# A change to a kernel

A Trainium2 kernel in raw Bass. Each change is traced through the code before it is run; then its result is given, and at the end why.

## The inputs

From the reference program:

~~~python
D_MODEL = 2048
BATCH = 1
SEQ = 512
DEPTH = 1
DEC_BATCH = 8
DEC_SEQ = 4
PAST_LEN = 4096
PAGE_SIZE = 128
HEAD_DIM = 128
N_META = 16
H_ATT = D_MODEL // 256
H_CONV = D_MODEL // 512
H_MLSTM = D_MODEL // 512
D_ATT = H_ATT * HEAD_DIM
D_CONV = H_CONV * HEAD_DIM
D_MLSTM = H_MLSTM * HEAD_DIM
D_MIX = D_ATT + D_CONV + D_MLSTM
CONV_WIDTH = 3
D_FF = 4 * D_MODEL
Q_BLOCK = 128
CHUNK = 128
D_IN = 3 * D_ATT + 3 * D_CONV + 4 * D_MLSTM + 2 * H_MLSTM
ALPHA = (2 * DEPTH) ** 0.25
BETA_INIT = (8 * DEPTH) ** -0.25
SB_SCALE = HEAD_DIM ** -0.5
SB_BIAS_INIT = -6.0
MLSTM_K_SCALE = HEAD_DIM ** -0.5
LN_EPS = 1e-5
RMS_EPS = 1e-6
kernel_name = 'hymba_sb_conv_mlstm_step'
_drawn_inputs = setup_inputs
def setup_inputs(seed: int = 0) -> dict:
    key = jax.random.key(seed)
    ks = jax.random.split(key, 23)
    f32 = jnp.float32
    n_pages = PAST_LEN // PAGE_SIZE
    n_phys = (DEC_BATCH * n_pages * 5) // 4
    def nrm(k, shape, scale=1.0):
        return jax.random.normal(k, shape, f32) * scale
    page_table = jax.random.permutation(ks[4], n_phys)[: DEC_BATCH * n_pages]
    page_table = page_table.reshape(DEC_BATCH, n_pages).astype(jnp.int32)
    return {
        'x_prompt': nrm(ks[0], (BATCH, SEQ, D_MODEL)),
        'x_sample': nrm(ks[1], (DEC_BATCH, DEC_SEQ, D_MODEL)),
        'cache_k': nrm(ks[2], (DEPTH, n_phys, PAGE_SIZE, H_ATT, HEAD_DIM)),
        'cache_v': nrm(ks[3], (DEPTH, n_phys, PAGE_SIZE, H_ATT, HEAD_DIM)),
        'page_table': page_table,
        'state_conv': nrm(ks[5], (DEPTH, DEC_BATCH, CONV_WIDTH - 1, D_CONV)),
        'state_C': nrm(ks[6], (DEPTH, DEC_BATCH, H_MLSTM, HEAD_DIM, HEAD_DIM), 0.1),
        'state_n': nrm(ks[7], (DEPTH, DEC_BATCH, H_MLSTM, HEAD_DIM), 0.1),
        'state_m': nrm(ks[8], (DEPTH, DEC_BATCH, H_MLSTM)),
        'meta_tokens': nrm(ks[9], (N_META, D_MODEL)),
        'w_in': nrm(ks[10], (DEPTH, D_MODEL, D_IN), D_MODEL ** -0.5),
        'sb_bias': SB_BIAS_INIT + nrm(ks[22], (DEPTH, H_ATT), 0.1),
        'conv_w': nrm(ks[11], (DEPTH, CONV_WIDTH, D_CONV), CONV_WIDTH ** -0.5),
        'b_i': nrm(ks[12], (DEPTH, H_MLSTM), 0.1),
        'b_f': 3.0 + nrm(ks[13], (DEPTH, H_MLSTM), 0.5),
        'g_mix': 1.0 + nrm(ks[14], (DEPTH, D_MIX), 0.05),
        'w_out': nrm(ks[15], (DEPTH, D_MIX, D_MODEL), BETA_INIT * D_MIX ** -0.5),
        'ln1_g': 1.0 + nrm(ks[16], (DEPTH, D_MODEL), 0.05),
        'ln1_b': nrm(ks[17], (DEPTH, D_MODEL), 0.02),
        'w_up': nrm(ks[18], (DEPTH, D_MODEL, D_FF), D_MODEL ** -0.5),
        'w_down': nrm(ks[19], (DEPTH, D_FF, D_MODEL), BETA_INIT * D_FF ** -0.5),
        'ln2_g': 1.0 + nrm(ks[20], (DEPTH, D_MODEL), 0.05),
        'ln2_b': nrm(ks[21], (DEPTH, D_MODEL), 0.02),
    }
def setup_inputs(seed=0):
    import zlib
    import numpy as np
    out = dict(_drawn_inputs(seed))
    spreads = {}
    factors = {'ln1_b': 2.687, 'ln2_b': 2.772}
    for name, (base, spread) in spreads.items():
        noise = np.random.default_rng([zlib.crc32(name.encode()), seed]).standard_normal(out[name].shape)
        drawn = base * np.exp(spread * noise) if base else spread * noise
        out[name] = __import__('jax').numpy.asarray(drawn.astype(out[name].dtype))
    for name, factor in factors.items():
        out[name] = (out[name] * factor).astype(out[name].dtype)
    return out
~~~

## The kernel

This version passes the check below. Parts that the changes do not touch are left out, as marked.

~~~python
from contextlib import ExitStack
import concourse.bass as bass
from concourse import mybir
F32 = mybir.dt.float32
F32R = mybir.dt.float32r
I32 = mybir.dt.int32
ALU = mybir.AluOpType
ACT = mybir.ActivationFunctionType
P = 128
D = 2048
KT = D // P
KH = KT // 2
NMETA, SEQ = 16, 512
TP = NMETA + SEQ
NB, NQ = 8, 4
NS = NB * NQ
T = TP + NS
HALF = T // 2
NTT = 5
TAIL = T - 4 * P
# ... lines 21 to 24 left out
HA, HC, HM = 8, 4, 4
HD = 128
NPAGE, PAGE = 32, 128
DFF = 4 * D
SCALE = HD ** -0.5
# ... lines 30 to 34 left out
U_MQ, U_MK, U_MV, U_MO = (3 * HA + 3 * HC + i * HM for i in range(4))
U_GATE = U_MO + HM
COL_GATE = U_GATE * HD
class Chain:
    def __init__(self, eng, sem, base=0):
        self.eng, self.sem, self.base, self.n = eng, sem, base, 0
    def __call__(self, ins):
        self.n += 1
        ins.then_inc(self.sem, 1)
        self.eng.wait_ge(self.sem, self.base + self.n)
# ... lines 45 to 58 left out
NSTEP = 8
# ... lines 60 to 102 left out
def phase_project(nc, dram, keep):
# ... lines 104 to 108 left out
    with ExitStack() as ctx:
        def sb(name, shape, dt=F32):
            return ctx.enter_context(nc.sbuf_tensor("prj_" + name, shape, dt))
        def sem(name):
            keep["prj_sems"].append(nc.alloc_semaphore("prj_" + name))
            return keep["prj_sems"][-1]
# ... lines 115 to 130 left out
        dec8, bias8 = cols[0:NB, 2 * NTT * HM:2 * NTT * HM + HM], cols[:, 2 * NTT * HM + HM:2 * NTT * HM + HM + HA]
# ... lines 132 to 146 left out
        S = ps("S", [P, 2, 512])
        O, X = ps("O", [P, 512]), ps("X", [P, 512])
        BANKS = [G[:, i, :] for i in range(4)] + [S[:, 0, :], S[:, 1, :], O[:, :], X[:, :]]
        x_in = [sem(f"x_in{i}") for i in range(NTT)]
        raw_full = [sem(f"raw_full{i}") for i in range(RAW)]
        stored = [sem(f"stored{i}") for i in range(STAGE)]
        k_in = [sem(f"k_in{i}") for i in range(2)]
        v_in = [sem(f"v_in{i}") for i in range(VR)]
        (x_ps, xh_done, xl_done, scratch_out, hi_done, lo_done, unit0_done, chunk_done, evac_done, consts, small_in, pages_in,
         table_in, kt_done, q_done, qk_done, p_done, dve, a_done, aT_ps, aT_done, av_done, o_copied, oT_ps,
         o_taken, gate_in, gate_dve, gate_act, gate_ps, gate_out, att_in) = (sem(x) for x in (
             "x_ps xh_done xl_done scratch_out hi_done lo_done unit0_done chunk_done evac_done consts small_in pages_in "
             "table_in kt_done q_done qk_done p_done dve a_done aT_ps aT_done av_done o_copied oT_ps "
             "o_taken gate_in gate_dve gate_act gate_ps gate_out att_in").split())
        v_in += [sem(f"v_last{i}") for i in range(EXTRA)]
# ... lines 162 to 184 left out
        def _(sp):
# ... lines 186 to 188 left out
            for t, (t0, r) in enumerate(TT):
# ... lines 190 to 192 left out
                elif t < 4:
# ... lines 194 to 197 left out
            def load_v(m):
                if value_before(m) is not None:
                    sp.wait_ge(av_done, value_before(m) + 1)
                elif m >= LAST:
# ... lines 202 to 217 left out
            def load_heads():
                sp.wait_ge(kt_done, NB * NSTEP)
                sp.dma_start(bias8, every_partition(dram["sb_bias"], HA)).then_inc(att_in, 16)
# ... lines 221 to 261 left out
        def _(po):
            G_ = nc.gpsimd
# ... lines 264 to 273 left out
            for quarter in range(4):
                ins = G_.iota(lane[32 * quarter:32 * (quarter + 1), :], pattern=[[0, NB * NSTEP]], base=0, channel_multiplier=1)
            ins.then_inc(consts, 1)
# ... lines 277 to 282 left out
            with nc.allow_non_contiguous_dma("128 words"):
                bias = dram["sb_bias"]
                for j in range(NJ):
                    for w in range(4):
                        for g in range(2):
                            row = 32 * j + 8 * w + NQ * g
                            po.dma_start(brow[row:row + NQ, :], bass.AP(bias.tensor, bias.offset + 2 * j + g, [[0, NQ], [1, 1]]))\
# ... lines 290 to 321 left out
        def _(pe):
# ... lines 323 to 365 left out
            def scores(k):
# ... lines 367 to 370 left out
                if s % 4 == 0 and b > 0:
                    pe.wait_ge(p_done, 2 * b - 1 + s // 4)
# ... lines 373 to 408 left out
            def turn_gates():
                pe.wait_ge(p_done, 2 * NB)
# ... lines 411 to 434 left out
        def _(ac):
# ... lines 436 to 443 left out
            for x in stage:
                A(x[:, 0:NMETA], ident[:, 0:NMETA], ACT.Copy, scale=0.0)
# ... lines 446 to 451 left out
            def evac(u):
# ... lines 453 to 464 left out
                if U_MO <= u < U_GATE:
                    ins = A(out, banks, ACT.Sigmoid)
                else:
                    ins = A(out, banks, ACT.Copy, scale=(SCALE if U_MK <= u < U_MV else 1.0))
                ins.then_inc(evac_done, 1)
# ... lines 470 to 473 left out
            def queries(b):
# ... lines 475 to 479 left out
                for quarter in range(4):
                    for db in range(4):
# ... lines 482 to 484 left out
                        ins = A(out, qs[32 * db:32 * (db + 1), :, NQ * b:NQ * (b + 1)].rearrange("p (j g) q -> p j g q", g=2), ACT.Copy)
                ins.then_inc(q_done, 1)
            def probabilities(b, half):
# ... lines 488 to 492 left out
                A(prob[:, 512 * half:512 * (half + 1)].rearrange("p (s i r) -> p s r i", s=4, r=NR),
                  S[:, half, :].rearrange("p (s r i) -> p s r i", s=4, r=NR), ACT.Sigmoid, bias=brow[:, 0:1], scale=SCALE).then_inc(p_done, 1)
# ... lines 495 to 505 left out
            for k in range(-QCHUNK, NSLOT):
# ... lines 507 to 532 left out
                if k == TAIL_SLOT + 3:
# ... lines 534 to 536 left out
                    A(x1, lf, ACT.Ln, bias=1.0).then_inc(gate_act, 1)
                if k == TAIL_SLOT + 4:
                    ac.wait_ge(gate_dve, 2)
                    A(drop, m_run, ACT.Exp, scale=-1.0)
# ... lines 541 to 544 left out
        def _(dv):
# ... lines 546 to 569 left out
            def kept(b, half):
                dv.wait_ge(p_done, 2 * b + half + 1)
                out = left[:, 1:513] if half else left[:, 513:1025]
                step(V.tensor_scalar(out, prob[:, 512 * half:512 * (half + 1)][:, ::-1], -1.0, 1.0, ALU.mult, ALU.add))
            def stick(b):
                kept(b, 1)
# ... lines 576 to 583 left out
            def take_output(b):
                dv.wait_ge(oT_ps, b + 1)
                for g in range(2):
                    src = X[:, g * HD:(g + 1) * HD].rearrange("p (j c) -> p j c", j=NJ)[:, :, NQ * g:NQ * (g + 1)]
                    ins = V.tensor_copy(o_dec[:, g:HA:2, NQ * b:NQ * (b + 1)], src)
                ins.then_inc(o_taken, 1)
# ... lines 590 to 599 left out
            def gates_scanned():
# ... lines 601 to 616 left out
                for q in range(NQ):
                    ins = V.tensor_tensor(f[:, q:NS:NQ], seg(fade, q), m0, ALU.add)
                ins.then_inc(gate_dve, 1)
# ... lines 620 to 625 left out
            for k in range(-QCHUNK, NSLOT):
# ... lines 627 to 636 left out
                if s == 5 and 0 <= b < NB:
                    kept(b, 0)
# ... lines 639 to 642 left out
                if k == TAIL_SLOT + 6:
                    gate_columns()
            take_output(NB - 1)
def phase_mix(nc, dram, keep, rest):
    ident, ones, o_dec, g_mix, hT = keep["ident"], keep["ones"], keep["o_dec"], keep["g_mix"], keep["hT"]
    w_raw, wh0, wl0 = rest["raw"], rest["wh0"], rest["wl0"]
    prj = dram["prj_scratch"]
    with ExitStack() as ctx:
        def sb(name, shape, dt=F32):
            return ctx.enter_context(nc.sbuf_tensor("mix_" + name, shape, dt))
        def sem(name):
            return ctx.enter_context(nc.semaphore("mix_" + name))
        def ps(name, shape):
            return ctx.enter_context(nc.psum_tensor("mix_" + name, shape, F32))
        att = [[sb(f"att{s}{j}", [P, T]) for j in range(3)] for s in range(2)]
        heads = keep["heads"] + [att[h % 2] for h in range(2, HA)]
        cnv = [[sb(f"cnv{s}{j}", [P, T]) for j in range(3)] for s in range(2)]
        mls = [[sb(f"mls{s}{j}", [P, T]) for j in range(4)] for s in range(2)]
        kvn = [sb(f"kvn{i}", [P, 2, NTT, HD]) for i in range(2)]
        shared = sb("shared", [P, 6 * T + 1 + 8 * P])
        prob = [shared[:, i * T:(i + 1) * T] for i in range(2)]
        left = shared[:, 3 * T:4 * T + 1]
        attn = [shared[:, (4 + i) * T + 1:(5 + i) * T + 1] for i in range(2)] + [shared[:, 2 * T:3 * T]]
        attnT = [shared[:, 6 * T + 1 + 4 * P * i:6 * T + 1 + 4 * P * (i + 1)].rearrange("p (k n) -> p k n", k=4) for i in range(2)]
        attnT4 = sb("attnT4", [P, NTT, TAIL])
        own = sb("own", [P, NS])
        not_prompt = keep["not_prompt"]
        unseen, unseen_tail = sb("unseen", [P, P], F32R), sb("unseen_tail", [TAIL, TAIL], F32R)
        mask_le, mask_tail_le = sb("mask_le", [P, P]), sb("mask_tail_le", [TAIL, TAIL])
        tn = sb("tn", [TAIL, HA])
        cols = sb("cols", [P, 2 * NTT * HM + HM + HA])
        b_col, e_col = (cols[:, i * NTT * HM:(i + 1) * NTT * HM].rearrange("p (t m) -> p t m", t=NTT) for i in range(2))
        dec8, bias8 = cols[0:NB, 2 * NTT * HM:2 * NTT * HM + HM], cols[:, 2 * NTT * HM + HM:2 * NTT * HM + HM + HA]
        gap_col, bias_not = sb("gap_col", [TAIL, 1]), sb("bias_not", [P, HA])
        bias_tail, bias_tail_not = sb("bias_tail", [TAIL, HA]), sb("bias_tail_not", [TAIL, HA])
        convw = sb("convw", [P, HC, 3])
        cnew = sb("cnew", [P, HC, 2 + 2 * NB])
        cout = sb("cout", [2 + 2 * NB, HC * HD])
        n0nat = sb("n0nat", [NB, HM, HD])
        n0T = sb("n0T", [P, HM, NB])
        csT = sb("csT", [P, HC, 2 * NB])
        cstate = sb("cstate", [2 * NB, HC * HD])
        sext = sb("sext", [P, NB * (2 + NQ)])
        uext, y = sb("uext", [P, T]), sb("y", [P, T])
        qsc = sb("qsc", [P, NB, TAIL])
        c0 = [sb(f"c0{i}", [P, NB, HD]) for i in range(2)]
        c0T = sb("c0T", [P, NB, HD + 1])
        m_row, sbc = sb("m_row", [P, HM, T]), sb("sbc", [P, HM, NS])
        wide = [TP, TP - P, TP - 2 * P, TP - 3 * P, TAIL]
        first = [sum(wide[0:k]) for k in range(NTT)]
        w_all = [shared[:, i * sum(wide):(i + 1) * sum(wide)] for i in range(2)]
        ws_all = shared[:, 2 * sum(wide):3 * sum(wide)]
        w = [[x[:, first[k]:first[k] + wide[k]] for k in range(NTT)] for x in w_all]
        ws = [ws_all[:, first[k]:first[k] + wide[k]] for k in range(NTT)]
        vn = [sb(f"vn{i}", [P, NTT, HD + 1]) for i in range(2)]
        kn = [kvn[i][:, 1, :, :] for i in range(2)]
        hn, vwp = kvn[0][:, 0, :, :], kvn[1][:, 0, :, :]
        vws = sb("vws", [TAIL, NB, HD])
        dens, inv = sb("dens", [P, NTT]), sb("inv", [P, NTT])
        cpr, npr, nsm = sb("cpr", [P, HD]), sb("npr", [1, HD]), sb("nsm", [NB, HD])
        sq = [x[:, 0:TM] for x in att[0] + att[1]] + [m_row[:, i, 0:TM] for i in range(HM)] + [x[:, 0:TM] for x in mls[0][2:4]]
        sd, rs = [mls[0][0][:, 0:HALF_M], keep["sd_late"]], mls[0][1][:, 0:HALF_M]
        pick = sb("pick", [P, 63])
        ident_r = sb("ident_r", [P, P], F32R)
        rs_hi, rs_lo = sb("rs_hi", [P, HALF_M], F32R), sb("rs_lo", [P, HALF_M], F32R)
        eps = sb("eps", [P, 1])
        G = [ps(f"G{i}", [P, 2, 512]) for i in range(2)]
        B4, B5, B6, B7 = (ps(f"B{i}", [P, 512]) for i in range(4, 8))
        S45 = [B4, B5]
        AT = [G[0][:, i, :] for i in range(2)]
        KV = [G[1][:, i, :] for i in range(2)]
        N = [G[0][:, t // 3, t % 3 * (HD + 1):(t % 3 + 1) * (HD + 1)] for t in range(NTT)]
        H4 = G[0][:, 1, 2 * (HD + 1):2 * (HD + 1) + TAIL]
        SCORE = [B4[:, 0:512], B6[:, 0:wide[1]], B4[:, 0:wide[2]], B5[:, 0:wide[3]], B5[:, 64:64 + TAIL]]
        att_in = [sem(f"att_in{i}") for i in range(2)]
        cnv_in = [sem(f"cnv_in{i}") for i in range(2)]
        c0_in = [sem(f"c0_in{i}") for i in range(2)]
        kv_out = [sem(f"kv_out{i}") for i in range(2)]
        mls_in = [sem(f"mls_in{i}") for i in range(2)]
        (small_in, state_in, consts, w_in, state_ps, state_taken, cols_taken, rows_in, kvT_done, kv_act, s_done, p_done, a_done,
# ... lines 723 to 734 stand in the diff
        nc.clear_and_free_semaphores(keep["prj_sems"])
        block = ctx.enter_context(nc.Block(no_gpsimd_drain=True))
        HALVES = [slice(0, HALF_M), slice(HALF_M, TM)]
        ORDER = (4, 3, 2, 1, 0)
        ML_ORDER = (0, 4, 1, 2, 3)
        ITEMS = NTT * HA
        @block.sync
        def _(sp):
            sp.dma_start(cstate[:, :], dram["state_conv"][0].rearrange("b j d -> (b j) d")).then_inc(state_in, 16)
            sp.dma_start(n0nat[:, :, :], dram["state_n"][0]).then_inc(state_in, 16)
            def load_att(h):
                if h >= 4:
                    sp.wait_ge(s_done, NTT * (h - 1))
                for j, u in enumerate((U_Q, U_K, U_V)):
                    sp.dma_start(att[h % 2][j][:, :], prj[u + h]).then_inc(att_in[h % 2], 16)
            def load_cnv(c):
                if c >= 2:
                    sp.wait_ge(conv_done, c - 1)
                for j, u in enumerate((U_BC, U_CC, U_XC)):
                    sp.dma_start(cnv[c % 2][j][:, :], prj[u + c]).then_inc(cnv_in[c % 2], 16)
            def load_mls(m):
                if m >= 2:
                    sp.wait_ge(num_ps, m - 1)
                    sp.wait_ge(h_done, m - 1)
                for j, u in enumerate((U_MQ, U_MK, U_MV, U_MO)):
                    sp.dma_start(mls[m % 2][j][:, :], prj[u + m]).then_inc(mls_in[m % 2], 16)
            def load_state(m):
                if m >= 2:
                    sp.wait_ge(m_out, 64 * (m - 1))
                sp.dma_start(c0[m % 2][:, :, :], dram["state_C"][0, :, m].rearrange("b v k -> v b k")).then_inc(c0_in[m % 2], 16)
            for h in range(2, 4):
                load_att(h)
            for m in range(2):
                load_mls(m)
                load_state(m)
            for c in range(2):
                load_cnv(c)
            rows = dram["gate_scratch"]
            for m in range(HM):
                sp.dma_start(m_row[:, m, :], every_partition(rows[m, 0:T], T)).then_inc(rows_in, 16)
                sp.dma_start(sbc[:, m, :], every_partition(rows[m, T:T + NS], NS)).then_inc(rows_in, 16)
            for u in range(2):
                sp.dma_start(w_raw[:, u, :, :], dram["w_out"][0][:, u * P:(u + 1) * P].rearrange("(k p) n -> p k n", p=P))\
                    .then_inc(w_in, 16)
            for h in range(4, HA):
                load_att(h)
            for n in range(2, HM):
                load_cnv(n)
                load_mls(n)
                load_state(n)
            sp.wait_ge(w_in, 32)
        @block.tensor
        def _(pe):
            mm, tr = nc.tensor.matmul, nc.tensor.transpose
            def turn_states():
                pe.wait_ge(state_in, 32)
                for c in range(HC):
                    tr(B7[:, 128 + c * 2 * NB:128 + (c + 1) * 2 * NB], cstate[:, c * P:(c + 1) * P], ident[0:2 * NB, 0:2 * NB])
                for m in range(HM):
                    last = tr(B7[:, 192 + m * NB:192 + (m + 1) * NB], n0nat[:, m, :], ident[0:NB, 0:NB])
                last.then_inc(state_ps, 1)
            def natural(v_T, k_T, v_bank, k_bank, tails):
                for t in range(4):
                    tr(v_bank[:, t * P:(t + 1) * P], v_T[:, t * P:(t + 1) * P], ident[:, :])
                for n, src in enumerate((v_T, k_T)):
                    tr(tails[0:TAIL, n * P:(n + 1) * P], src[:, 4 * P:T], ident[:, :])
                for t in range(4):
                    last = tr(k_bank[:, t * P:(t + 1) * P], k_T[:, t * P:(t + 1) * P], ident[:, :])
                last.then_inc(kvT_done, 1)
            def scores(i):
# ... lines 805 to 824 stand in the diff
                    last = mm(bank[:, w - P:w], ident_r[:, :], unseen[:, :], start=False, stop=True)
                last.then_inc(s_done, 1)
            def turn(i):
                h, n = divmod(i, NTT)
                t = ORDER[n]
                r = TT[t][1]
                pe.wait_ge(a_done, i + 1)
                if i >= 2:
                    pe.wait_ge(aT_done, i - 1)
                if n == 0:
                    pe.wait_ge(kv_act, h + 1)
                    mm(B6[:, 320:320 + NS], along_row(tn[0:TAIL, h:h + 1], P), ident[0:TAIL, NMETA:TAIL], start=True, stop=True)
                for k in range(t + 1):
                    kr = TT[k][1]
                    last = tr(AT[i % 2][0:kr, k * r:(k + 1) * r], attn[i % 3][0:r, k * P:k * P + kr], ident[0:r, 0:r])
                last.then_inc(aT_ps, 1)
            def weigh(i):
                h, n = divmod(i, NTT)
                t = ORDER[n]
                r = TT[t][1]
                pe.wait_ge(aT_done, i + 1)
                if n == 0:
                    pe.wait_ge(kv_act, h + 1)
                if n == 1 and h > 0:
                    pe.wait_ge(o_free, h)
                elif n == 1:
                    pe.wait_ge(state_taken, 1)
                out = B6[:, 256:256 + TAIL] if t == 4 else B7[:, t * P:(t + 1) * P]
                for k in range(t + 1):
                    kr = TT[k][1]
                    aT = attnT4[0:kr, k, :] if t == 4 else attnT[n % 2][0:kr, k, :]
                    last = mm(out, kvn[h % 2][0:kr, 0, k, :], aT, start=(k == 0), stop=(k == t))
                last.then_inc(o_ps, 1)
            for i in range(ITEMS + 3):
                h, n = divmod(i, NTT)
                if i < ITEMS:
                    scores(i)
                if i == 1:
                    turn_states()
                if 0 <= i - 2 < ITEMS:
                    turn(i - 2)
                if i < ITEMS and n == 0:
                    q_T, k_T, v_T = heads[h]
                    if h > 0:
                        pe.wait_ge(tail_done, h)
                    natural(v_T, k_T, KV[0], KV[1], B6)
                if i >= 3:
                    weigh(i - 3)
            pe.wait_ge(o_free, HA)
            pe.wait_ge(tail_done, HA)
            def begin(m):
                q_T, k_T, v_T, o_T = mls[m % 2]
                pe.wait_ge(mls_in[m % 2], 64 * (m // 2 + 1))
                if m > 0:
                    pe.wait_ge(c0_copied, m)
                natural(v_T, k_T, KV[0], KV[1], B6)
            def similar(m, k):
                q_T, k_T, v_T, o_T = mls[m % 2]
                k0, kr = TT[k]
                if k == 0:
                    mm(SCORE[0], k_T[:, 0:P], q_T[:, 0:512], start=True, stop=True)
                    return mm(B5[:, 0:NMETA], k_T[:, 0:P], q_T[:, 512:TP], start=True, stop=True)
                end = T if k == 4 else TP
                return mm(SCORE[k][0:kr, :], k_T[:, k0:k0 + kr], q_T[:, k0:end], start=True, stop=True)
            def turn_state(m):
                pe.wait_ge(c0_in[m % 2], 16 * (m // 2 + 1))
# ... lines 891 to 936 left out
                last.then_inc(cs_ps, 1)
            def pick_heads(i, c):
                pe.wait_ge(sq_done, GROUP_AT[i])
                for j in range(4):
                    last = mm(G[1][32 * j:32 * (j + 1), c, 0:HALF_M], pick[:, 31 - i:63 - i],
                              sq[(4 * i + j) % len(sq)][:, c * HALF_M:(c + 1) * HALF_M], start=(i == 0), stop=(i == KT // 4 - 1))
                if c == 1:
                    last.then_inc(sq_ps, 1)
            for m in range(HM):
                begin(m)
                similar(m, 0)
                similar(m, 4).then_inc(sml_ps, 1)
                if m > 0:
                    turn_head(m - 1)
                pe.wait_ge(kv_act, HA + m + 1)
                similar(m, 1).then_inc(sml_ps, 1)
                if m > 0:
                    update_prompt(m - 1)
                pe.wait_ge(w_done, NTT * m + 1)
                similar(m, 2).then_inc(sml_ps, 1)
                pe.wait_ge(w_done, NTT * m + 2)
                similar(m, 3).then_inc(sml_ps, 1)
                if m > 0:
                    update_samples(m - 1)
                turn_state(m)
                if m == HM - 1:
                    pe.wait_ge(consts, 5)
                    pe.wait_ge(c0_copied, HM)
                    for c in range(2):
                        pick_heads(0, c)
                gather(m)
            for i in (1, 2):
                for c in range(2):
                    pick_heads(i, c)
            turn_head(HM - 1)
            for c in range(2):
                pick_heads(KT // 4 - 1, c)
            update_prompt(HM - 1)
            for c in range(HC):
                last = tr(B4[0:2 + 2 * NB, c * P:(c + 1) * P], cnew[:, c, :], ident[:, :])
            last.then_inc(cnew_ps, 1)
            pe.wait_ge(sd_done, 2)
            pe.wait_ge(rs_done, 2)
            for h in range(KT):
                if h >= len(SPREAD):
                    pe.wait_ge(norm_done, h - len(SPREAD) + 1)
                out, row = SPREAD[h % len(SPREAD)][:, 0:HALF_M], root_row(h)
                mm(out, along_row(ident_r[:, row:row + 1], P), rs_hi[:, :], start=True, stop=False)
                mm(out, along_row(ident_r[:, row:row + 1], P), rs_lo[:, :], start=False, stop=True).then_inc(bc_ps, 1)
                if h == len(SPREAD) - 1:
                    update_samples(HM - 1)
        @block.scalar
        def _(ac):
            A = nc.scalar.activation
            step = Chain(ac, act)
            def sigmoid(i):
                h, n = divmod(i, NTT)
                t = ORDER[n]
                r = TT[t][1]
                w = T if t == 4 else (t + 1) * P
                ac.wait_ge(s_done, i + 1)
                if i >= 2:
                    ac.wait_ge(a_done, i - 1)
                if i >= 3:
                    ac.wait_ge(aT_ps, i - 2)
# ... lines 1002 to 1012 stand in the diff
                ins.then_inc(p_done, 1)
            def copy_aT(i):
                h, n = divmod(i, NTT)
                t = ORDER[n]
                r = TT[t][1]
                bank = AT[i % 2]
                ac.wait_ge(aT_ps, i + 1)
                if t == 4:
                    if h > 0:
                        ac.wait_ge(o_ps, NTT * (h - 1) + 1)
                    A(attnT4[:, 0:4, :], bank[:, 0:4 * r].rearrange("p (k r) -> p k r", k=4), ACT.Copy)
                    A(attnT4[0:r, 4, :], bank[0:r, 4 * r:5 * r], ACT.Copy).then_inc(aT_done, 1)
                else:
                    if i >= 3:
                        ac.wait_ge(o_ps, i - 1 if n >= 3 else i - 2)
                    A(attnT[n % 2][:, 0:t + 1, :], bank[:, 0:(t + 1) * P].rearrange("p (k r) -> p k r", k=t + 1),
                      ACT.Copy).then_inc(aT_done, 1)
            A(ident_r[:, :], ident[:, :], ACT.Copy)
            A(unseen_tail[:, :], keep["mask_tail"], ACT.Copy)
            A(unseen[:, :], keep["mask_lt"], ACT.Copy).then_inc(unseen_done, 1)
            ac.wait_ge(cols_taken, 1)
            for i in range(ITEMS + 3):
                h, n = divmod(i, NTT)
                if i < ITEMS:
                    sigmoid(i)
                if 0 <= i - 2 < ITEMS:
                    copy_aT(i - 2)
                if i < ITEMS and n == 0:
                    ac.wait_ge(kvT_done, h + 1)
                    if h >= 2:
                        ac.wait_ge(kv_out[h % 2], 96 * (h // 2))
                        ac.wait_ge(o_ps, NTT * (h - 1))
                    out = kvn[h % 2]
                    A(out[:, 1, 0:4, :], KV[1][:, :].rearrange("p (t d) -> p t d", t=4), ACT.Copy)
                    A(out[:, 0, 0:4, :], KV[0][:, :].rearrange("p (t d) -> p t d", t=4), ACT.Copy)
                    A(out[0:TAIL, :, 4, :], B6[0:TAIL, 0:2 * HD].rearrange("p (n d) -> p n d", n=2), ACT.Copy).then_inc(kv_act, 1)
                if n == 3 and h > 0:
                    ac.wait_ge(o_ps, NTT * h)
                    A(hT[:, h - 1, 0:512], B7[:, :], ACT.Copy).then_inc(o_free, 1)
            ac.wait_ge(o_ps, NTT * HA)
            A(hT[:, HA - 1, 0:512], B7[:, :], ACT.Copy).then_inc(o_free, 1)
            def square(h):
                if h >= len(sq):
                    ac.wait_ge(sq_ps, 1)
                A(sq[h % len(sq)], hT[:, h, NMETA:T], ACT.Square).then_inc(sq_done, 1)
            def exponentials(m, places):
                for n in places:
                    k = ML_ORDER[n]
                    x = w[m % 2][k][0:TT[k][1], :]
                    ac.wait_ge(e_arg, NTT * m + n + 1)
                    A(x, x, ACT.Exp).then_inc(e_done, 1)
            for m in range(HM):
                v, k_nat, wm = vn[m % 2], kn[m % 2], w[m % 2]
                ac.wait_ge(kvT_done, HA + m + 1)
                if m >= 2:
                    ac.wait_ge(cs_ps, m - 1)
                else:
                    ac.wait_ge(kv_out[m], 96 * HA // 2)
                A(v[:, 0:4, 0:HD], KV[0][:, :].rearrange("p (t d) -> p t d", t=4), ACT.Copy)
                A(v[0:TAIL, 4, 0:HD], B6[0:TAIL, 0:HD], ACT.Copy)
                A(k_nat[:, 0:4, :], KV[1][:, :].rearrange("p (t d) -> p t d", t=4), ACT.Copy)
                A(k_nat[0:TAIL, 4, :], B6[0:TAIL, HD:2 * HD], ACT.Copy).then_inc(kv_act, 1)
                exponentials(m, range(NTT) if m == 0 else range(2, NTT))
                if m == 0:
                    ac.wait_ge(tail_done, HA)
# ... lines 1078 to 1080 left out
                if m == 2:
                    ac.wait_ge(w_in, 32)
                    A(wh0[:, :, :], w_raw[:, 0, :, :], ACT.Copy).then_inc(w_hi0, 1)
# ... lines 1084 to 1092 left out
                for n in range(2):
                    ins = A(c0T[:, 4 * n:4 * n + 4, 0:HD], KV[n].rearrange("p (b v) -> p b v", b=4), ACT.Copy)
                ins.then_inc(c0_copied, 1)
# ... lines 1096 to 1102 left out
                for k in range(NTT):
                    kr = NMETA if k == 4 else P
                    last_col = TP - 1 - TT[k][0]
                    A(vwp[0:kr, k, :], v[0:kr, k, 0:HD], ACT.Copy, scale=wm[k][0:kr, last_col:last_col + 1])
                for b in range(NB):
                    col = NMETA + NQ * b + NQ - 1
                    ins = A(vws[:, b, :], v[0:TAIL, 4, 0:HD], ACT.Copy, scale=wm[4][0:TAIL, col:col + 1])
                ins.then_inc(vw_done, 1)
# ... lines 1111 to 1122 left out
                for t, (t0, r) in enumerate(TT):
                    ins = A(hn[0:r, t, :], N[t][0:r, 0:HD], ACT.Copy, scale=inv[0:r, t:t + 1])
                ins.then_inc(hn_done, 1)
# ... lines 1126 to 1128 left out
            for c in range(2):
                A(sd[c], G[1][:, c, 0:HALF_M], ACT.Sqrt, scale=1.0 / HD, bias=eps[:, 0:1]).then_inc(sd_done, 1)
# ... lines 1131 to 1135 left out
        def _(dv):
# ... lines 1137 to 1139 left out
            V.tensor_scalar(bias_not[:, :], bias8, -1.0, None, ALU.mult)
            step(V.tensor_copy(gap_col[:, :], not_prompt))
            step(V.tensor_scalar(bias_tail[:, :], bias8[0:TAIL, :], gap_col[:, :], None, ALU.add))
# ... lines 1143 to 1148 left out
            def stick(i):
# ... lines 1150 to 1154 left out
                dv.wait_ge(p_done, i + 1)
# ... lines 1156 to 1162 left out
            for i in range(ITEMS + 4):
# ... lines 1164 to 1170 left out
                if n == 3 and h < HA:
                    dv.wait_ge(o_ps, NTT * h + 1)
                    step(V.tensor_tensor(own[:, :], o_dec[:, h, :], B6[:, 320:320 + NS], ALU.mult))
                    V.tensor_copy(hT[:, h, 512:TP], B6[:, 256:256 + NMETA])
                    V.tensor_tensor(hT[:, h, TP:T], own[:, :], B6[:, 256 + NMETA:256 + TAIL], ALU.add).then_inc(tail_done, 1)
# ... lines 1176 to 1203 left out
            def weights(m, n):
# ... lines 1205 to 1213 left out
                if k == 0:
                    V.tensor_tensor(out[:, 0:512], wk[:, 0:512], SCORE[0], ALU.mult)
                    ins = V.tensor_tensor(out[:, 512:TP], wk[:, 512:TP], B5[:, 0:NMETA], ALU.mult)
                else:
                    ins = V.tensor_tensor(out[0:kr, :], wk[0:kr, :], SCORE[k][0:kr, :], ALU.mult)
                ins.then_inc(w_done, 1)
            def old_state(m):
                q_T = mls[m % 2][0]
# ... lines 1222 to 1224 left out
                V.tensor_tensor(diag, q_T[:, TP:T].rearrange("p (b q) -> p b q", b=NB),
# ... lines 1226 to 1249 left out
            def update_samples(m):
                dv.wait_ge(cs_ps, m + 1)
                state = c0[m % 2]
                for b in range(NB):
                    last = NQ * b + NQ - 1
                    ins = V.scalar_tensor_tensor(state[:, b, :], state[:, b, :], sbc[:, m, last:last + 1],
                                                 G[0][:, b // 4, b % 4 * P:(b % 4 + 1) * P], ALU.mult, ALU.add)
                ins.then_inc(head_done, 1)
# ... lines 1258 to 1280 left out
            dv.wait_ge(w_hi0, 1)
# ... lines 1282 to 1289 left out
            for h in range(KT):
                x = hT[:, h, NMETA:NMETA + HALF_M]
                dv.wait_ge(bc_ps, h + 1)
                V.scalar_tensor_tensor(x, x, g_mix[:, h:h + 1], SPREAD[h % len(SPREAD)][:, 0:HALF_M], ALU.mult, ALU.mult)\
                    .then_inc(norm_done, 1)
# ... lines 1295 to 1297 left out
        def _(po):
            G_ = nc.gpsimd
# ... lines 1300 to 1346 left out
def twice(bank):
    return bass.AP(bank.tensor, bank.offset, [bank.ap[0], [0, 2], bank.ap[1]])
# ... lines 1349 to 1359 left out
def phase_out(nc, dram, keep, big):
# ... lines 1361 to 1363 left out
    with ExitStack() as ctx:
# ... lines 1365 to 1372 left out
        def sem(name):
            return ctx.enter_context(nc.semaphore("out_" + name))
# ... lines 1375 to 1380 left out
        ident_r = sb("ident_r", [P, P], F32R)
# ... lines 1382 to 1386 left out
        raw_full = [sem(f"raw_full{i}") for i in range(2)]
        xr_in = [sem(f"xr_in{i}") for i in range(2)]
        (hi_done, lo_done, unit_done, y_done, consts, small_in,
         hh_done, hl_done, total_done, shift_done, c_done, c2_done, c2_ps, sd1_done,
         x1_done, acc_done, stat_done, sub_done, mul_done, bc_ps, norm_done, dve) = (sem(x) for x in (
             "hi_done lo_done unit_done y_done consts small_in "
             "hh_done hl_done total_done shift_done c_done c2_done c2_ps sd1_done "
             "x1_done acc_done stat_done sub_done mul_done bc_ps norm_done dve").split())
# ... lines 1395 to 1426 left out
        def _(po):
            G_ = nc.gpsimd
            G_.memset(eps[:, 1:2], LN_EPS).then_inc(consts, 1)
            for c, cols in enumerate(HALVES):
                for n in range(KT - 1):
# ... lines 1432 to 1434 left out
                    if n == 0:
                        ins = G_.tensor_copy(total[:, cols], y[:, 0, cols])
                    else:
                        po.wait_ge(total_done, (KT - 1) * c + n)
                        ins = G_.tensor_tensor(total[:, cols], total[:, cols], y[:, n, cols], ALU.add)
                    ins.then_inc(total_done, 1)
        @block.tensor
        def _(pe):
# ... lines 1443 to 1455 left out
            def over_features(bank, rows, c, start, stop):
                return mm(bank[:, c, 0:HALF_M], ones[:, :], rows[:, HALVES[c]], start=start, stop=stop)
            def spread(h):
                if h >= len(SPREAD):
                    pe.wait_ge(norm_done, h - len(SPREAD) + 1)
                row = along_row(ident_r[:, root_row(h):root_row(h) + 1], P)
                mm(SPREAD[h % len(SPREAD)], row, root_hi[:, :], start=True, stop=False)
                mm(SPREAD[h % len(SPREAD)], row, root_lo[:, :], start=False, stop=True).then_inc(bc_ps, 1)
            def early_mean(c):
                if c == 0:
                    pe.wait_ge(norm_done, KT)
# ... lines 1467 to 1514 left out
        def _(ac):
# ... lines 1516 to 1522 left out
            def split(n):
                for i in range(2):
                    split_part(n, i)
# ... lines 1526 to 1531 left out
            def mean_of(c, times):
                A((centre if times == EARLY * P else shift)[:, HALVES[c]], R[:, c, 0:HALF_M], ACT.Copy, scale=-1.0 / times)\
                    .then_inc(shift_done, 1)
            def deviation(c):
                ac.wait_ge(stat_done, 4 * c + 5)
                A(rs[:, HALVES[c]], rs[:, HALVES[c]], ACT.Sqrt, bias=eps[:, 1:2]).then_inc(sd1_done, 1)
            def scale(k, c):
                x = y[:, k, HALVES[c]]
                ac.wait_ge(mul_done, KT * c + k + 1)
                A(x, x, ACT.Identity, scale=vecs[:, 0, k:k + 1], bias=vecs[:, 1, k:k + 1]).then_inc(x1_done, 1)
# ... lines 1542 to 1546 left out
            split(1)
            A(ident_r[:, :], ident[:, :], ACT.Copy)
# ... lines 1549 to 1551 left out
            for j in range(NPASS - 1):
                split(j + 2)
                c, u = divmod(j, KT)
                for h in second_half(j):
                    ac.wait_ge(norm_done, h + 1)
# ... lines 1557 to 1570 left out
                if LN0_AT <= j < LN0_AT + KH:
                    for k in range(2 * (j - LN0_AT), 2 * (j - LN0_AT) + 2):
                        scale(k, 0)
# ... lines 1574 to 1579 left out
            for k in range(KT):
                scale(k, 1)
# ... lines 1582 to 1585 left out
        def _(dv):
# ... lines 1587 to 1592 left out
            def split(n):
                for i in range(2):
                    split_part(n, i)
# ... lines 1596 to 1643 left out
            split(1)
            V.reciprocal(rs[:, HALVES[1]], sd_late).then_inc(stat_done, 1)
            for j in range(NPASS - 1):
# ... lines 1647 to 1659 left out
                split(j + 2)
                for h in second_half(j):
                    x = hT[:, h, HALVES[1]]
                    dv.wait_ge(bc_ps, h + 1)
                    V.scalar_tensor_tensor(x, x, g_mix[:, h:h + 1], SPREAD[h % len(SPREAD)], ALU.mult, ALU.mult).then_inc(norm_done, 1)
# ... lines 1665 to 1704 left out
def phase_ff(nc, dram, keep, big):
# ... lines 1706 to 1716 left out
    W = HALF_M
    Q = [raw[i // 2][:, KH * (i % 2):KH * (i % 2) + KH, :] for i in range(4)]
    all_raw = keep["raw"][:, :, :, :].rearrange("p a k n -> p (a k n)")
    with ExitStack() as ctx:
        def sem(name):
            return ctx.enter_context(nc.semaphore("ff_" + name))
# ... lines 1723 to 1743 left out
        COMBOS = 7
        PLACE = (6, 3, 4, 2, 0, 1, 5)
        made = [base[:, KT * T - 4 * W:KT * T + 4 * W], over("made1", [P, 8 * W], U_AT)[:, :]]
        split = [[base[:, (2 * i + j) * COMBOS * W:(2 * i + j + 1) * COMBOS * W] for j in range(2)] for i in range(2)]
# ... lines 1748 to 1761 left out
        X = [[G[2 * i + d // 2][:, d % 2, :] for d in range(DOWN)] for i in range(2)]
        SAMPLE = MEAN = X[1][3]
        QUARTERS = [slice(WIDE * d, WIDE * (d + 1)) for d in range(DOWN)]
        DVE_AT = {x: n + 1 for n, x in enumerate(
            ("moments s", "square s", "moments 0", "centre 0", "scale s", "gain s", "out s", "out 0", "moments 1", "centre 1",
# ... lines 1767 to 1772 left out
        raw_full = [sem(f"raw_full{i}") for i in range(4)]
        five_full = [sem(f"five_full{i}") for i in range(7)]
        spilled = [sem(f"spilled{i}") for i in range(2)]
        win_in = [sem(f"win_in{i}") for i in range(COMBOS)]
        y_in = [sem(f"y_in{i}") for i in range(2)]
        (hi_done, lo_done, up_done, sum_done, copied, added, relu_done, positive, uh_done, low_done, down_ps, y_done, turned,
         sums_made, combo_hi, combo_lo, y_out, small_in, sample_ps, end_act, end_dve, end_pool, dve, stored) = (
            sem(x) for x in ("hi_done lo_done up_done sum_done copied added relu_done positive uh_done low_done down_ps y_done turned "
                             "sums_made combo_hi combo_lo y_out small_in sample_ps end_act end_dve end_pool dve stored".split()))
# ... lines 1782 to 1838 left out
        def _(sp):
# ... lines 1840 to 1860 left out
            def spill(b):
# ... lines 1862 to 1864 left out
                for j in range(2):
                    sp.dma_start(dram["u_scratch"][chunk, j, :, :, k, :].rearrange("c p t -> p c t"),
                                 split[i][j].rearrange("p (c t) -> p c t", c=COMBOS)).then_inc(spilled[i], 16)
# ... lines 1868 to 1922 left out
            for v in range(NVISIT - 1):
# ... lines 1924 to 1941 left out
                elif more and 3 <= p < 6:
# ... lines 1943 to 1982 left out
        def _(pe):
# ... lines 1984 to 2015 left out
            def seven(g):
                banks, wide = banks_of(g), g < NUP
                v = g - NUP
                for n, (role, x) in enumerate(PRODUCTS):
                    pe.wait_ge(lo_done, base_of(g) + n + 1)
                    if n == 0:
                        if g == 0:
                            pe.wait_ge(copied, 4)
                        elif g == 1:
                            pe.wait_ge(y_done, FIRST_ADDS)
                        elif g < NUP + 2:
# ... lines 2027 to 2030 left out
                    elif wide and n in (3, 5, 6):
                        pe.wait_ge(copied, 4 + 4 * g + {3: 1, 5: 3, 6: 4}[n])
                    elif n in (3, 5, 6):
# ... lines 2034 to 2063 left out
            def down_last(base):
# ... lines 2065 to 2067 left out
                for t in range(NT):
                    if t >= 2:
                        pe.wait_ge(end_dve, DVE_AT[f"centre {t - 2}"])
                    for d in range(DOWN):
                        if t == 0:
                            pe.wait_ge(lo_done, base + d + 1)
                        if t == 1 and d == 3:
                            pe.wait_ge(end_dve, DVE_AT["scale s"])
                        w_hi, w_lo = (flat(x).rearrange("p (k n) -> p k n", k=FB) for x in slots[d])
                        bank = X[t % 2][d]
                        for k in range(FB):
                            mm(bank, uh_end[:, 1 - k, tokens(t)], w_hi[:, k, :], start=(k == 0), stop=False)
                            mm(bank, ul_end[:, 1 - k, tokens(t)], w_hi[:, k, :], start=False, stop=False)
                            mm(bank, uh_end[:, 1 - k, tokens(t)], w_lo[:, k, :], start=False, stop=False)
                        for j in range(4):
                            last = mm(bank[:, j * P:(j + 1) * P], y[:, 4 * d + j, tokens(t)], ident_a, start=False, stop=(j == 3))
# ... lines 2084 to 2098 left out
        def _(ac):
            A = nc.scalar.activation
            def high(n, src, wide=True):
                if n >= FIRST + RING:
                    ac.wait_ge(up_done, n - FIRST - RING + DOWN + 1)
                elif n >= DOWN + RING:
                    ac.wait_ge(down_ps, 4 * (n - DOWN - RING + 1))
                elif n >= RING:
# ... lines 2107 to 2143 left out
            def copy(out, bank, g, n):
                ac.wait_ge(up_done, product_at(g, n))
                A(out, bank, ACT.Copy).then_inc(copied, 1)
# ... lines 2147 to 2158 left out
            def combos_high(b):
# ... lines 2160 to 2165 left out
                A(split[i][0].bitcast(F32R), combos(b), ACT.Copy).then_inc(combo_hi, 1)
# ... lines 2167 to 2201 left out
            A(ident_a, ident[:, :], ACT.Copy, scale=ALPHA).then_inc(end_act, 1)
            ac.wait_ge(end_pool, POOL_AT["part_sum"])
            some = part_sum[:, 64:96]
            A(select.rearrange("p (a n) -> p a n", a=4), bass.AP(some.tensor, some.offset, [some.ap[0], [0, 4], some.ap[1]]),
              ACT.Copy, scale=0.25).then_inc(end_act, 1)
            ac.wait_ge(sample_ps, PE_AT["rows"])
            A(rows, SAMPLE, ACT.Copy).then_inc(end_act, 1)
            def deviation(t):
                ac.wait_ge(end_dve, DVE_AT[f"moments {t}"])
                s = 4 * (t % 2)
                A(mv[:, s + 2:s + 3], mv[:, s + 1:s + 2], ACT.Sqrt, bias=eps).then_inc(end_act, 1)
            ac.wait_ge(sample_ps, PE_AT["var"])
            A(mv_s[:, 4:5], MEAN[:, 1:2], ACT.Sqrt, bias=eps).then_inc(end_act, 1)
            deviation(0)
            ac.wait_ge(end_dve, DVE_AT["scale s"])
            A(out_s, rows, ACT.Identity, scale=mv_s[:, 4:5], bias=mv_s[:, 5:6]).then_inc(end_act, 1)
# ... lines 2218 to 2220 left out
        def _(dv):
# ... lines 2222 to 2319 left out
            for g in range(NUP):
# ... lines 2321 to 2336 left out
                V.tensor_tensor(split[half_of(b - 1)][1].bitcast(F32R), combos(b - 1), split[half_of(b - 1)][0], ALU.subtract).then_inc(combo_lo, 1)
# ... lines 2338 to 2392 left out
            def statistics(t, banks):
                for d in banks:
                    dv.wait_ge(down_ps, KT + DOWN * t + d + 1)
                    ins = V.bn_stats(stats[:, d, :], X[t % 2][d])
                return ins
# ... lines 2398 to 2400 left out
            def centre(t):
                s = 4 * (t % 2)
                dv.wait_ge(end_dve, DVE_AT[f"moments {t}"])
                for i in range(2):
                    last = V.scalar_tensor_tensor(
# ... lines 2406 to 2455 left out
        def _(po):
            G_ = nc.gpsimd
            def made_sum(out, in0, in1, op):
                G_.tensor_tensor(out, in0, in1, op).then_inc(sums_made, 1)
            for b in range(1, NUP + 1):
# ... lines 2461 to 2463 left out
                elif b > 2:
# ... lines 2465 to 2550 left out
~~~

## The check

Each version is built for the chip and then run in the instruction-level simulator with its race detector on. The run must end, and the outputs must be finite and agree with the reference within bounds. A version can fail by a data race, a semaphore race, a deadlock, NaN or inf, wrong values, a read of memory that it has not written, or a refusal by the build. The simulator fills memory that was never written with NaN and refuses most reads of bytes that still belong to an earlier tile.

## Change 1, to the kernel above

~~~diff
--- before.py
+++ after.py
@@ -723,12 +723,12 @@
          aT_ps, aT_done, o_ps, o_free, tail_done, dve, act, pool, cnew_ps, cout_done, conv_done,
          c0_ps, c0_copied, sml_ps, w_done, qsc_done, num_ps, den_done, hn_done, h_ps, h_done, vw_done,
          cp_ps, cs_ps, head_done, e_arg, e_done, m_out, sq_done, sq_ps, sd_done, rs_done, bc_ps,
-         norm_done, w_hi0, unseen_done) = (sem(x) for x in (
+         norm_done, w_hi0, unseen_done, short_done) = (sem(x) for x in (
              "small_in state_in consts w_in state_ps state_taken cols_taken rows_in kvT_done kv_act s_done p_done a_done "
              "aT_ps aT_done o_ps o_free tail_done dve act pool cnew_ps cout_done conv_done "
              "c0_ps c0_copied sml_ps w_done qsc_done num_ps den_done hn_done h_ps h_done vw_done "
              "cp_ps cs_ps head_done e_arg e_done m_out sq_done sq_ps sd_done rs_done bc_ps "
-             "norm_done w_hi0 unseen_done").split())
+             "norm_done w_hi0 unseen_done short_done").split())
         SPREAD = (G[1][:, 0, :], G[1][:, 1, :], B5, B6)
         SQ_ORDER = (*range(11), 12, 13, 14, 11, 15)
         GROUP_AT = [max(SQ_ORDER.index(h) for h in range(4 * i, 4 * i + 4)) + 1 for i in range(KT // 4)]
@@ -805,20 +805,24 @@
                 h, n = divmod(i, NTT)
                 t = ORDER[n]
                 q_T, k_T, v_T = heads[h]
+                bank = S45[i % 2]
+                if n == 1:
+                    pe.wait_ge(short_done, h + 1)
+                elif i >= 2:
+                    pe.wait_ge(p_done, i - 1)
                 if n == 0:
                     if h >= 2:
                         pe.wait_ge(att_in[h % 2], 48 * (h // 2))
+                    mm(bank[0:TAIL, 0:4 * P], q_T[:, 4 * P:T], k_T[:, 0:4 * P], start=True, stop=True)
+                    short = S45[(i + 1) % 2][0:TAIL, 0:TAIL]
                     if i > 0:
                         pe.wait_ge(p_done, i)
-                    mm(S45[0][0:TAIL, 0:4 * P], q_T[:, 4 * P:T], k_T[:, 0:4 * P], start=True, stop=True)
-                    mm(S45[1][0:TAIL, 0:TAIL], q_T[:, 4 * P:T], k_T[:, 4 * P:T], start=True, stop=False)
-                    if i == 0:
+                    else:
                         pe.wait_ge(unseen_done, 1)
-                    last = mm(S45[1][0:TAIL, 0:TAIL], ident_r[0:TAIL, 0:TAIL], unseen_tail[:, :], start=False, stop=True)
+                    mm(short, q_T[:, 4 * P:T], k_T[:, 4 * P:T], start=True, stop=False)
+                    last = mm(short, ident_r[0:TAIL, 0:TAIL], unseen_tail[:, :], start=False, stop=True)
                 else:
-                    pe.wait_ge(p_done, i if n < 3 else i - 1)
                     w = (t + 1) * P
-                    bank = S45[(t + 1) % 2]
                     if t > 0:
                         mm(bank[:, 0:w - P], q_T[:, t * P:w], k_T[:, 0:w - P], start=True, stop=True)
                     mm(bank[:, w - P:w], q_T[:, t * P:w], k_T[:, w - P:w], start=True, stop=False)
@@ -1002,11 +1006,11 @@
                 seen, kept = prob[i % 2][0:r, :], attn[i % 3][0:r, :]
                 if t == 4:
                     bias, bias_off = bias_tail[:, h:h + 1], bias_tail_not[:, h:h + 1]
-                    A(seen[:, 4 * P:T], S45[1][0:r, 0:TAIL], ACT.Sigmoid, bias=bias8[0:r, h:h + 1], scale=SCALE)
-                    A(seen[:, 0:4 * P], S45[0][0:r, 0:4 * P], ACT.Sigmoid, bias=bias, scale=SCALE)
-                    ins = A(kept[:, 0:4 * P], S45[0][0:r, 0:4 * P], ACT.Sigmoid, bias=bias_off, scale=-SCALE)
+                    A(seen[:, 4 * P:T], S45[(i + 1) % 2][0:r, 0:TAIL], ACT.Sigmoid, bias=bias8[0:r, h:h + 1], scale=SCALE).then_inc(short_done, 1)
+                    A(seen[:, 0:4 * P], S45[i % 2][0:r, 0:4 * P], ACT.Sigmoid, bias=bias, scale=SCALE)
+                    ins = A(kept[:, 0:4 * P], S45[i % 2][0:r, 0:4 * P], ACT.Sigmoid, bias=bias_off, scale=-SCALE)
                 else:
-                    bank = S45[(t + 1) % 2]
+                    bank = S45[i % 2]
                     ins = A(seen[:, 0:w], bank[0:r, 0:w], ACT.Sigmoid, bias=bias8[0:r, h:h + 1], scale=SCALE)
                     if w > P:
                         ins = A(kept[:, 0:w - P], bank[0:r, 0:w - P], ACT.Sigmoid, bias=bias_not[0:r, h:h + 1], scale=-SCALE)
~~~

### Trace

1. Hunks in order.
 - Hunk 1 appends `short_done` to the unpacked names and to the string of names, one more `mix_` semaphore.
 - Hunk 2, `scores(i)` on PE: every item now takes `bank = S45[i % 2]`. The waits move to the top: `short_done` for n == 1, otherwise `p_done >= i - 1` from i = 2. For n == 0 the 512-column product goes to `S45[i % 2]` and the TAIL-column product to `short`, in `S45[(i + 1) % 2]`, behind `p_done >= i` or `unseen_done`.
 - Hunk 3, `sigmoid(i)` on ACT: reads follow the same parity, and the short read increments `short_done`.

2. Names. The tuple ends `norm_done, w_hi0, unseen_done, short_done` and the string ends in the same order, so the unpack gives the right handle. The printed list was 49 names and becomes 50; with five pairs that makes 60 `mix_` semaphores. The `prj_sems` are still held while these are allocated, because `nc.clear_and_free_semaphores(keep["prj_sems"])` comes later. They are 31 names, `x_in` 5, `k_in` 2, plus RAW, STAGE, VR and EXTRA, whose values are left out. The Trainium skill's overview gives 256 semaphores per NeuronCore, of which some are reserved; 60 and roughly 50 leave room.

3. Shapes. TAIL = 560 - 512 = 48. Long output: `bank[0:TAIL, 0:4 * P]`, 48 x 512 fp32, one whole bank. Short: 48 x 48 at the start of the other bank. For n = 1..4 the width w is 512, 384, 256, 128, all within one bank. The operands of the matmuls are those of the old lines; only the bank differs. ACT reads `S45[(i + 1) % 2][0:r, 0:TAIL]` with r = TAIL, which matches what PE wrote.

4. Head 0 by hand. i = 0: h = 0, n = 0, no wait at the top. Long goes to B4. `short` is in B5, after `pe.wait_ge(unseen_done, 1)`, which comes after the ACT copies that fill `ident_r`, `unseen_tail` and `unseen`. Then `last` increments `s_done` to 1.
 ACT: `ac.wait_ge(s_done, 1)`, reads B5 short, `short_done` becomes 1, reads B4 twice, `p_done` becomes 1.
 i = 1: t = 3, bank B5. Wait: `short_done >= 1`. Does anything else still read B5? Only the short read of item 0, which is the instruction carrying that increment. So PE writes B5 while ACT may be reading B4: different banks, no collision.
 i = 2: bank B4, `p_done >= 1`. That increment is on the last read of B4 by item 0, and the earlier read of B4 precedes it in ACT's strict FIFO.
 i = 3: bank B5, `p_done >= 2`: item 1's reads are over. i = 4: B4, `p_done >= 3`: item 2's reads are over.

5. Head 1, where the parity flips. i = 5: bank S45[1] = B5, waits `p_done >= 4`, so items 0..3 are finished; item 3 was the last user of B5. The long product is written while ACT may read item 4 in B4. Then `short` is `S45[0]` = B4, behind `p_done >= 5`: item 4 is finished. ACT reads short at `S45[6 % 2]` = B4 and long at `S45[5 % 2]` = B5, matching.
 i = 6: bank B4, `short_done >= 2`. Could the count 2 be met by something earlier? Each head increments once, on ACT alone, and head 1's increment comes only after `s_done >= 6`. Value 2 therefore means head 1's short read. The wait is monotone, and only one engine increments.
 i = 7: B5, `p_done >= 6`, item 5's long reads over.

6. Last head. i = 35: long B5, `p_done >= 34` covers item 33 in B5; short B4 after `p_done >= 35` covers item 34. i = 36: B4, `short_done >= 8`; eight heads give exactly 8. i = 39: B5, `p_done >= 38` covers item 37. Afterwards `similar(0, 0)` writes B4 and B5 behind `pe.wait_ge(o_free, HA)`, whose increment waits for `o_ps` 40; weighing item 39 required `aT_done` 40, whose copy needed `aT_ps` 40, whose turn needed `a_done` 40, and `stick` waits `p_done`. All S45 reads are over.

7. Accumulation bits. In the short product `start=True` clears the bits of its bank in the written quadrants; does that spoil an open group? The long product lies in the other bank and is closed with `stop=True`. For n >= 1 the second start in the same bank clears the bits of the closed first columns, data kept, as the Trainium skill's PSUM page says; nothing accumulates onto those columns afterwards. The `start=False` add lands on bits that the preceding product set.

8. Did the removed, stronger waits protect other memory? Old n = 1 waited `p_done >= i` and old n = 2 likewise. PE's other writes carry their own waits: `turn` has `a_done`, `aT_done` and `kv_act`; `weigh` has `aT_done`, `o_free` or `state_taken`; `natural` waits `tail_done` from h = 1. Is `natural(h)` ordered after ACT's KV reads of head h - 1? `turn(5(h-1))` waited `kv_act >= h` on PE earlier. Closed there. ACT's `prob` and `attn` reuse hangs on `a_done` and `aT_ps` in `sigmoid`, untouched. The SBUF reload `load_att` waits `s_done >= 5(h-1)`, the last score of head h - 2, and PE completes matmuls in program order; the same head's `natural` was issued earlier.

9. Early reads of inputs. The long product now precedes `p_done >= i`; are `q_T`, `k_T` there? For h >= 2 `pe.wait_ge(att_in[h % 2], 48 * (h // 2))` stands just before it. Heads 0 and 1 come from `keep["heads"]`, as in the old first line, with no wait in either form.

10. Deadlock. PE at i = 5h + 1 needs ACT's short read of item 5h, which needs `s_done` (already issued), `a_done >= 5h - 1` and `aT_ps >= 5h - 2`. The latter comes from `turn(5h - 3)`, issued in iteration 5h - 1; `a_done` 5h - 1 belongs to item 5h - 2, already scored. No loop arises: the old code at the same place asked for the whole of item 5h, which is more. ACT's `copy_aT(5h - 2)` and the KV copy after `sigmoid(5h)` depend on PE iteration 5h, which precedes `scores(5h + 1)`. The remaining waits are weaker than before.

11. Hidden lines. `stick`'s body is partly left out; whether it touches S45 is not printed. Its printed wait is `p_done`, and its naming of `prob`, `left` and `attn` points to SBUF.

12. Weighing. Every bank reuse is ordered by parity and a matching count, ACT and PE agree on banks, and the semaphore counts agree. The riskiest new access is the n == 1 write into the short bank, closed by `pe.wait_ge(short_done, h + 1)` and ACT's `.then_inc(short_done, 1)`; next is the early long write, closed by `pe.wait_ge(p_done, i - 1)`. The forecast is a pass, the remaining doubt lying with the unprinted lines.

Verdict before the run: it passes the check (chance of passing: 93 in 100).

### Result

The version passed the check. It also gave the right result on a Trainium2 chip.

## Why change 1 passed

A near version failed with a data race:

~~~text
PsumBankConflict: PSUM bank conflict (core 0): Activation READ(mix_B6) and the earlier PE WRITE(mix_B6) both use PSUM bank 6, partitions 0-31, and nothing orders them: the earlier instruction is PE instruction #8340 and engine Activation is only synchronized with PE instructions through #8334.
Prior Instruction I-14879 :  PE Matmult out=[dt.float32@mix_B6_set+128:[[512, 48], [1, 128]]] in=[dt.float32@ident_set:[[128, 128], [1, 128]], dt.float32@base_set+5168:[[10048, 128], [1, 48]]] start_tensor_calc=True stop_tensor_calc=True is_transpose=True tile_size=(128, 64) tile_position=(0, 0) 
[cut]
~~~

From that version to this one (the hunks that bear on the fault; one other is left out):

~~~diff
--- before.py
+++ after.py
@@ -710,5 +710,4 @@
         B4, B5, B6, B7 = (ps(f"B{i}", [P, 512]) for i in range(4, 8))
         S45 = [B4, B5]
-        S_TAIL = B6[0:TAIL, 512 - TAIL:512]
         AT = [G[0][:, i, :] for i in range(2)]
         KV = [G[1][:, i, :] for i in range(2)]
@@ -808,5 +807,7 @@
                 q_T, k_T, v_T = heads[h]
                 bank = S45[i % 2]
-                if i >= 2:
+                if n == 1:
+                    pe.wait_ge(short_done, h + 1)
+                elif i >= 2:
                     pe.wait_ge(p_done, i - 1)
                 if n == 0:
@@ -814,8 +815,11 @@
                         pe.wait_ge(att_in[h % 2], 48 * (h // 2))
                     mm(bank[0:TAIL, 0:4 * P], q_T[:, 4 * P:T], k_T[:, 0:4 * P], start=True, stop=True)
-                    mm(S_TAIL, q_T[:, 4 * P:T], k_T[:, 4 * P:T], start=True, stop=False)
-                    if i == 0:
+                    short = S45[(i + 1) % 2][0:TAIL, 0:TAIL]
+                    if i > 0:
+                        pe.wait_ge(p_done, i)
+                    else:
                         pe.wait_ge(unseen_done, 1)
-                    last = mm(S_TAIL, ident_r[0:TAIL, 0:TAIL], unseen_tail[:, :], start=False, stop=True)
+                    mm(short, q_T[:, 4 * P:T], k_T[:, 4 * P:T], start=True, stop=False)
+                    last = mm(short, ident_r[0:TAIL, 0:TAIL], unseen_tail[:, :], start=False, stop=True)
                 else:
                     w = (t + 1) * P
@@ -1003,5 +1007,5 @@
                 if t == 4:
                     bias, bias_off = bias_tail[:, h:h + 1], bias_tail_not[:, h:h + 1]
-                    A(seen[:, 4 * P:T], S_TAIL, ACT.Sigmoid, bias=bias8[0:r, h:h + 1], scale=SCALE)
+                    A(seen[:, 4 * P:T], S45[(i + 1) % 2][0:r, 0:TAIL], ACT.Sigmoid, bias=bias8[0:r, h:h + 1], scale=SCALE).then_inc(short_done, 1)
                     A(seen[:, 0:4 * P], S45[i % 2][0:r, 0:4 * P], ACT.Sigmoid, bias=bias, scale=SCALE)
                     ins = A(kept[:, 0:4 * P], S45[i % 2][0:r, 0:4 * P], ACT.Sigmoid, bias=bias_off, scale=-SCALE)
~~~

The trap is the place of the 48-by-48 short product. Here it lands in `S45[(i + 1) % 2]`, B4 or B5, which `natural` never writes. After item 0, which finds the bank unused, it may enter only after `pe.wait_ge(p_done, i)`, and the next score item enters that bank only after `pe.wait_ge(short_done, h + 1)`, raised by the ACT read itself. From i = 2 the banks of all items but n == 1 alternate behind `pe.wait_ge(p_done, i - 1)`.

In the near version the short product was `S_TAIL`, the last columns of B6. Once `s_done` rose, ACT could read it while PE went on to `natural`, whose tail transposes write B6 columns 0 to 255. The message names the second such transpose, `mix_B6_set+128`. From the synchronized #8334 to #8340 are six instructions, which fit four V transposes and two tail transposes; with no `turn` between, this is likely head 0. The columns differ, but bank 6 and partitions 0-31 are shared.

The deciding rule comes from the message and from the Trainium skill's PSUM page: two engines on one bank and quadrant collide, whatever the columns. That the near version could harm a chip, if the two accesses meet at the same time, follows from that page; no run of it there is shown. The kernel before the change kept the short product in `S45[1]`, away from B6.

The trace in hindsight. Steps 4 to 6 decided it: parity, `p_done` and `short_done` counts, head by head, and they recount correctly. Step 10 is false in "The remaining waits are weaker than before": for n of 3 and 4 the old wait was already `i - 1`, so it is unchanged, and the short product still waits for `p_done` to reach `i`. The absence of deadlock stands without it. Step 2's "roughly 50" rested on RAW, STAGE, VR and EXTRA, which are not printed; step 11 rested on the hidden body of `stick`. Step 11 is also unsupported in "its naming of `prob`, `left` and `attn`": the printed lines of `stick(i)` in `phase_mix` show only the `p_done` wait and name no buffer. The pass, on simulator and chip, settles the build's room for semaphores and shows no conflict from that body. The trace did not remark that the short product stays out of B6, the near version's fault.

To carry over. When a PSUM product moves to another bank, list every read or write that another engine may issue to the new bank before the read ends, disjoint columns included, and find the wait that orders each.
